# Two transformer layers: sliding-window attention with mLSTM, then forgetting attention

A Trainium2 kernel in Tile, and a series of changes to it. Each change is traced through the code, then its result is given.

Weights stream through `raw` tiles by `nc.sync` DMA and are split into `hi` and `lo` tiles, six slots each. `gemm` then issues three matmuls per weight tile and row block into a PSUM accumulator. PSUM is divided into two pools of four banks, `pa` and `pm`. In layer 0 each attention group is a Python generator; `next` calls place its steps (scores, copies of the 16-bit halves into `h`, DMA transposes, joins, value matmuls) between parts of the projections, and `split_plain` leaves its result in `mh` and `ml`. Dependencies between engines are tracked in the order in which the code traces the accesses, and a tile waits at its first write until a slot of its tag is released.

## The inputs

The reference program's inputs, by name, type and shape:

~~~text
x: float32 [1, 256, 2048]
norm_mix: float32 [2, 2048]
norm_ffn: float32 [2, 2048]
norm_final: float32 [2048]
w_in_even: float32 [1, 2048, 4616]
w_out_even: float32 [1, 2048, 2048]
swa_sinks: float32 [1, 16]
mlstm_b_i: float32 [1, 4]
mlstm_b_f: float32 [1, 4]
mlstm_head_gain: float32 [1, 1024]
w_in_odd: float32 [1, 2048, 6160]
fox_b_f: float32 [1, 16]
w_out_odd: float32 [1, 2048, 2048]
w_gate: float32 [2, 2048, 5632]
w_up: float32 [2, 2048, 5632]
w_down: float32 [2, 5632, 2048]
~~~

## The kernel

This version passes the check below. Parts that the changes do not touch are left out, as marked.

~~~python
from contextlib import ExitStack
import concourse.bass as bass
import concourse.tile as tile
from concourse import mybir
from concourse._compat import with_exitstack
F32 = mybir.dt.float32
BF16 = mybir.dt.bfloat16
F32R = mybir.dt.float32r
U16 = mybir.dt.uint16
AF = mybir.ActivationFunctionType
ALU = mybir.AluOpType
AX = mybir.AxisListType.X
PSUM = bass.MemoryType.PSUM
DRAM = bass.MemoryType.DRAM
P = 128
D = 2048
S = 256
NT = S // P
KT = D // P
FF = 5632
NB = 512
CK = 2
EPS = 1e-5
NEG = -1.0e30
SWA_H, HD, KVH = 16, 64, 4
ML_H, QK, VD = 4, 128, 256
FOX_H, FD = 16, 128
OFF_QS, OFF_KS = 0, 1024
OFF_QM, OFF_KM, OFF_VM, OFF_OM = 1536, 2048, 2560, 3584
CAP = 15.0
FILL = 16
WARM = 12
ORDER = ((0, 0), (0, 1), (1, 2), (0, 3), (1, 4), (0, 5), (1, 6), (0, 7))
DOWN = {
# ... lines 35 to 37 left out
DOWN_END = ((0, 0), (0, 1), (1, 2), (0, 3), (0, 5), (1, 4), (0, 6), (0, 7))
QK_ORDER = ((0, 0), (0, 1), (1, 2), (0, 4), (1, 3), (0, 5), (1, 6), (0, 7))
V_AT = 8
TURN_QK = (0, 1, 2, 3)
SCORES_AT = -1
HEAD_STEPS = ((0, 1), (0, 2), (0, 1, 3), (2, 1), (0, 3), (1, 2), (2, 3))
TURN_AT = (1, 2, 3, 5)
TURN_DOWN = (2, 3, 4, 6)
MID = 6
MID_DOWN = (4, 5, 5)
RAWS = 4
PARTS = (0, 3, 7, 11)
PASS = ((0, 1, 2, 3), (4, 5, 6), (7, 8, 9, 10))
DOWN_TURNED = ((0, 0), (0, 1), (1, 2), (0, 3), (1, 6), (0, 7), (1, 4), (0, 5))
def mixed_of(order):
    return [p for w, p in order if w]
# ... lines 54 to 74 left out
):
    nc = tc.nc
    sp_ = ctx.enter_context(tc.tile_pool(name="split", bufs=1))
    xh = sp_.tile([P, KT, S], F32R, name="xh")
    xl = sp_.tile([P, KT, S], F32R, name="xl")
    mh = sp_.tile([P, KT, S], F32R, name="mh")
    ml = sp_.tile([P, KT, S], F32R, name="ml")
    wp = ctx.enter_context(tc.tile_pool(name="wp", bufs=6))
    wr = ctx.enter_context(tc.tile_pool(name="wr", bufs=4))
    cp = ctx.enter_context(tc.tile_pool(name="cp", bufs=1))
    sm = ctx.enter_context(tc.tile_pool(name="sm", bufs=2))
    fill = ctx.enter_context(tc.tile_pool(name="fill", bufs=1)).tile([P, FILL], F32, name="fill")
    nc.gpsimd.memset(fill[:, 0:8], 0.0)
    pa = ctx.enter_context(tc.tile_pool(name="pa", bufs=4, space=PSUM))
    pm = ctx.enter_context(tc.tile_pool(name="pm", bufs=4, space=PSUM))
    dp = ctx.enter_context(tc.tile_pool(name="dp", bufs=1, space=DRAM))
    warm = cp.tile([P, 1], F32, name="warm")
# ... lines 92 to 94 left out
    gp = early.enter_context(tc.tile_pool(name="gp", bufs=1))
    xc = gp.tile([P, KT, S], F32, name="xc")
    gT = cp.tile([P, 4 * KT], F32, name="gT")
# ... lines 98 to 101 left out
    def load_raw(w, k0, c0, n, pool=wr, bufs=4):
        raw = pool.tile([P, CK, NB], F32, tag="raw", name="raw", bufs=bufs)
        load[0] = nc.sync.dma_start(
            raw[:, :, 0:n], w[k0 * P : (k0 + CK) * P, c0 : c0 + n].rearrange("(k p) n -> p k n", p=P)
        )
        return raw
    wi = w_in_even[0]
    h = cp.tile([P, NT, D], F32, name="h")
# ... lines 110 to 112 left out
    def load_first(k0):
        raw = wr.tile([P, CK, NB], F32, tag="raw", name="raw", bufs=4)
        for a in range(CK):
            k = k0 + a
            load[0] = nc.sync.dma_start(raw[:, a, :], wi[k * P : (k + 1) * P, OFF_KS : OFF_KS + NB])
        firsts.append(raw)
        ahead.append(raw)
# ... lines 120 to 125 left out
    ones = cp.tile([P, P], F32, name="ones")
    nc.gpsimd.memset(ones, 1.0)
    pw = pm.tile([P, 4, P], F32, tag="pm", name="pw")
    for i in range(WARM):
        nc.tensor.matmul(pw[:, i % 4, :], ones, ones, start=True, stop=True)
    ident = cp.tile([P, P], F32, name="ident")
# ... lines 132 to 135 left out
    upper = cp.tile([P, P], F32, name="upper")
# ... lines 137 to 139 left out
    mhalf = cp.tile([P, 8], F32, name="mhalf")
    nc.gpsimd.memset(mhalf, -0.5)
    bias_g = cp.tile([P, 8], F32, name="bias_g")
    sink = cp.tile([P, SWA_H], F32, name="sink")
    bias_f = cp.tile([P, FOX_H], F32, name="bias_f")
    def small_loads():
        nc.sync.dma_start(bias_g[:, 0:4], mlstm_b_i[0].partition_broadcast(P))
        nc.sync.dma_start(bias_g[:, 4:8], mlstm_b_f[0].partition_broadcast(P))
        nc.sync.dma_start(sink, swa_sinks[0].partition_broadcast(P))
        nc.sync.dma_start(bias_f, fox_b_f[0].partition_broadcast(P))
# ... lines 150 to 157 left out
    def load_chunk(w, k0, c0, n):
        raw = ahead.pop(0) if ahead else load_raw(w, k0, c0, n)
        return split_chunk(raw, n, CK if any(raw is f for f in firsts) else 1)
    def split_chunk(raw, n, parts=1):
        hi = wp.tile([P, CK, NB], F32R, tag="hi", name="hi")
        lo = wp.tile([P, CK, NB], F32R, tag="lo", name="lo")
# ... lines 164 to 176 left out
    def new_acc():
        return [pa.tile([P, NB], F32, tag="acc", name="acc") for _ in range(NT)]
    def run_due(todo, step):
        while todo and todo[0][0] <= step:
            with tc.issue_after(latest[0].ins):
                todo.pop(0)[1]()
    def gemm(acc, lhs, w, c0, n, k_from, k_to, k_all, skew=1, halves=None):
        k0 = k_from
        while k0 < k_to:
            last = k_to == k_all and k0 + skew * CK >= k_all
            chunks = [load_chunk(w, kc, c0, n) for kc in range(k0, k_all if last else k0 + CK, CK)]
            order = [(i, t) for i in range(len(chunks) * CK) for t in range(NT)]
            if last:
                order.sort(key=lambda it: it[1])
            order = [(i, t, acc[t], 0, n, 0) for i, t in order]
            if last and halves:
                head = [it for it in order if it[1] < NT - 1]
                end = [it[0] for it in order if it[1] == NT - 1]
                order = head + [
                    (i, NT - 1, half, a * n // 2, (a + 1) * n // 2, k0) for a, half in enumerate(halves) for i in end
                ]
            for i, t, bank_, c0_, c1_, begins in order:
                k = k0 + i
                hi, lo = (c[:, i % CK, c0_:c1_] for c in chunks[i // CK])
                ah, al = lhs(k)
                ts = slice(t * P, (t + 1) * P)
                o = bank_[:, 0 : c1_ - c0_]
                ends = k == k_all - 1 or bool(halves and t == NT - 1 and not last and k == k_all - skew * CK - 1)
                nc.tensor.matmul(o, ah[:, ts], hi, start=(k == begins), stop=False)
                nc.tensor.matmul(o, ah[:, ts], lo, start=False, stop=False)
                last_mm[0] = nc.tensor.matmul(o, al[:, ts], hi, start=False, stop=ends)
            k0 += len(chunks) * CK
    def x_of(k):
        return xh[:, k, :], xl[:, k, :]
    def m_of(k):
        return mh[:, k, :], ml[:, k, :]
    def project(w, c0, n):
        acc = new_acc()
        gemm(acc, x_of, w, c0, n, 0, KT, KT)
        return acc
    sums = {}
    def square_sum(key, n):
        if n == 0:
            sums[key] = sm.tile([P, NT, 4], F32, tag="ss", name="ss")
        for t in range(NT):
            junk = sm.tile([P, NB], BF16, tag="junk", name="junk", bufs=1)
# ... lines 223 to 225 left out
    def rstd(key):
        tot = sm.tile([P, NT], F32, tag="tot", name="tot")
        nc.vector.reduce_sum(tot, sums[key], axis=AX)
        nc.vector.tensor_scalar(tot, tot, 1.0 / D, EPS, op0=ALU.mult, op1=ALU.add)
        r = sm.tile([P, NT], F32, tag="r", name="r")
# ... lines 231 to 242 left out
    def turn_planes(turned, flat):
        if len(turned) == 1:
            nc.sync.dma_start_transpose(turned[0], flat.rearrange("p b n -> p (b n)"))
            return
        for b in range(2):
            nc.sync.dma_start_transpose(turned[b], flat[:, b, :])
    def join_planes(cb, turned):
        for b in range(2):
            one = turned[b] if len(turned) == 2 else turned[0][:, 8 * b : 8 * b + 8, :]
            nc.scalar.copy(
                cb[:, :, b].rearrange("p (k t q) -> p k t q", k=4, t=NT), one.rearrange("p (t k) q -> p k t q", t=NT)
            )
    def turn_scaled(room, idx, n, extra=None):
        hu = h[:, :, n * NB : (n + 1) * NB].bitcast(U16).rearrange("p t (n b) -> p t n b", b=2)
        flat, turned, ct = room.turn_tiles(n % 2)
        for b in range(2):
            nc.scalar.copy(flat[:, b, :].rearrange("p (t n) -> p t n", t=NT), hu[:, :, :, b])
        def start():
            with tc.issue_after(load[0].ins):
                turn_planes(turned, flat)
# ... lines 263 to 278 left out
                def copies(full, half=half, pair=pair):
                    for i in range(2):
                        g = gT[:, idx * KT + 2 * pair + i : idx * KT + 2 * pair + i + 1]
                        nc.scalar.mul(full[:, i, :], cols[:, 2 * half + i, :], g)
                sums_of(room, extra[0][:, m, :, :], extra[1][:, m, :, :], copies)
        return start, join
    def split_plain(dst_h, dst_l, src):
        last_split[0] = nc.scalar.copy(dst_h, src)
        nc.vector.tensor_tensor(out=dst_l, in0=src, in1=dst_h.bitcast(F32), op=ALU.subtract)
    def add_out(acc, n):
        for t in range(NT):
            o = h[:, t, n * NB : (n + 1) * NB]
            nc.vector.tensor_tensor(out=o, in0=acc[t], in1=o, op=ALU.add)
    def transpose_many(dst, srcs, ps=(pm, "pm")):
        m = len(srcs)
        pt = ps[0].tile([P, 4, P], F32, tag=ps[1], name="ptm")
        for i, s_ in enumerate(srcs):
            nc.tensor.transpose(pt[:, i, :], s_, ident)
        nc.vector.tensor_copy(dst, pt[:, 0:m, :])
    def attention(sp, q_of, k_of, v_of, dv, scale, bias0, bias1, k_tile, sinks=None, negc=None, s=None, ps=((pm, "pm"), (pm, "pm")), flats=None):
        if s is None:
            whole = sp.tile([P, 4, 3 * P], F32, tag="s", name="s", bufs=2)
            s = [whole[:, a:4:2, :] for a in range(2)]
        for half in range(2):
            hs = slice(half, 4, 2)
            p0 = ps[half][0].tile([P, 2, P], F32, tag=ps[half][1], name="p0")
# ... lines 305 to 310 left out
            p1 = ps[half][0].tile([P, 2, S], F32, tag=ps[half][1], name="p1")
# ... lines 312 to 318 left out
        mx = sm.tile([P, NT, 4], F32, tag="mx", name="mx")
# ... lines 320 to 322 left out
        neg = sm.tile([P, NT, 4], F32, tag="neg", name="neg")
        den = sm.tile([P, NT, 4], F32, tag="den", name="den")
# ... lines 325 to 339 left out
        if sinks is not None:
            es = sm.tile([P, NT, 4], F32, tag="es", name="es")
# ... lines 342 to 344 left out
        rec = sm.tile([P, NT, 4], F32, tag="rec", name="rec")
        nc.vector.reciprocal(rec, den)
        for b in range(NT):
            for j in range(4):
                e = s[j % 2][:, j // 2, parts[b]]
                last_mul[0] = nc.vector.tensor_scalar(e, e, rec[:, b, j : j + 1], None, op0=ALU.mult)
        wide = sinks is None or k_tile < 4
        if sinks is None:
            t01 = sp.tile([P, 6, S], F32, tag="t01", name="t01", bufs=1)
        if flats:
            n = 6 * P
            fu = [f[:, 0:n].bitcast(U16) for f in flats]
            if wide and sinks is not None:
                t01 = sp.tile([P, 6, S], F32, tag="t01", name="t01", bufs=1)
            at = (t01.rearrange("p g s -> p (g s)") if wide else whole.rearrange("p j n -> p (j n)"))
            tu = at.bitcast(U16).rearrange("p (h i q) -> p h i q", h=2, q=P)
            if sinks is not None:
                yield
            for half in range(2):
                su = s[half].bitcast(U16).rearrange("p j (n b) -> p j n b", b=2)
                for b in range(2):
                    to = fu[half][:, b * n : (b + 1) * n].rearrange("p (j n) -> p j n", j=2)
                    if sinks is None or k_tile >= 4:
                        nc.scalar.copy(to, su[:, :, :, b])
                    else:
                        nc.vector.tensor_copy(to, su[:, :, :, b])
            yield
            with tc.issue_after(load[0].ins):
                for half in range(2):
                    nc.sync.dma_start_transpose(tu[:, half, :, :], fu[half])
            yield
            for half in range(2):
                cb = fu[half].rearrange("p (n b) -> p n b", b=2)
                for b in range(2):
                    nc.scalar.copy(cb[:, :, b].rearrange("p (i q) -> p i q", q=P), tu[:, half, 6 * b : 6 * b + 6, :])
            joined = [f[:, 0:n].rearrange("p (j n) -> p j n", j=2) for f in flats]
            yield
            per = P // dv
            pool, tag = (pa, "acc") if sinks is None else (pm, "pm")
            for q in range(0, 4 // per, 2):
                po = pool.tile([P, 2, S], F32, tag=tag, name="po")
                for i in range(2):
                    for u in range(per):
                        j = (q + i) * per + u
                        o, e = po[u * dv : (u + 1) * dv, i, :], joined[j % 2][:, j // 2, :]
                        nc.tensor.matmul(o, v_of(j, 0), e[:, 0:S], start=True, stop=False)
                        nc.tensor.matmul(o[:, P:S], v_of(j, 1), e[:, S : 3 * P], start=False, stop=True)
                ks = slice(k_tile + q, k_tile + q + 2)
                split_plain(mh[:, ks, :], ml[:, ks, :], po)
            return
        yield
        if sinks is None:
            t0, t1 = t01[:, 0:4, :], t01[:, 4:6, :].rearrange("p a (j q) -> p (a j) q", q=P)
        else:
            t01 = sp.tile([P, 6, S], F32, tag="t01", name="t01", bufs=1)
            t0, t1 = t01[:, 0:4, :], t01[:, 4:6, :].rearrange("p a (j q) -> p (a j) q", q=P)
        for half in range(2):
            pt = pm.tile([P, 2, S], F32, tag="pm", name="pp")
            for jj in range(2):
                j = 2 * half + jj
                for b in range(NT):
                    nc.tensor.transpose(pt[:, jj, b * P : (b + 1) * P], s[j % 2][:, j // 2, b * P : (b + 1) * P], ident)
            nc.scalar.copy(t0[:, 2 * half : 2 * half + 2, :], pt)
        pt = pm.tile([P, 4, P], F32, tag="pm", name="pp1")
        for j in range(4):
            nc.tensor.transpose(pt[:, j, :], s[j % 2][:, j // 2, 2 * P : 3 * P], ident)
        nc.vector.tensor_copy(t1, pt)
        def pv(po, j):
            nc.tensor.matmul(po, v_of(j, 0), t0[:, j, :], start=True, stop=False)
            nc.tensor.matmul(po[:, P : 2 * P], v_of(j, 1), t1[:, j, :], start=False, stop=True)
        yield
        per = P // dv
        for q in range(0, 4 // per, 2):
            po = pm.tile([P, 2, S], F32, tag="pm", name="po")
            for i in range(2):
                for u in range(per):
                    pv(po[u * dv : (u + 1) * dv, i, :], (q + i) * per + u)
            ks = slice(k_tile + q, k_tile + q + 2)
            split_plain(mh[:, ks, :], ml[:, ks, :], po)
    def run_next(pending):
        if pending:
            with tc.issue_after(latest[0].ins):
                pending.pop(0)()
    def out_proj(w, idx, key, extra, room, begun=None, lead=0):
        last = KT - 4
        pending = []
        if lead:
            second = [new_acc() for _ in range(2)]
            gemm(second[0], m_of, w, 2 * NB, NB, 0, lead, KT)
        for n0 in (0, 2):
            if n0 == 0 and begun:
                accs = begun
            else:
                accs = second if lead else [new_acc() for _ in range(2)]
            for i in range(2):
                if n0:
                    for k0 in range(0, last, 4):
                        if i or k0 >= lead:
                            gemm(accs[i], m_of, w, (n0 + i) * NB, NB, k0, k0 + 4, KT)
                        if (k0 or lead) if i else k0 >= lead:
                            run_next(pending)
                gemm(accs[i], m_of, w, (n0 + i) * NB, NB, last, KT, KT)
                add_out(accs[i], n0 + i)
                pending += turn_scaled(room, idx, n0 + i, extra)
                square_sum(key, n0 + i)
            if n0 == 0:
                pending = pending[0::2] + pending[1::2]
        return pending
    def three(o, ah, al, hi, lo, start, stop):
        nc.tensor.matmul(o, ah, hi, start=start, stop=False)
        nc.tensor.matmul(o, ah, lo, start=False, stop=False)
        nc.tensor.matmul(o, al, hi, start=False, stop=stop)
    def bank(par, name):
        return pm.tile([P, NB], F32, tag="pm", name=name) if par else pa.tile([P, NB], F32, tag="acc", name=name)
    class Room:
        def __init__(self, pool, raws=RAWS, two=None):
            self.pool, self.raws, self.two_ = pool, raws, two
        def raw(self, m, w, k0, c0):
            if self.two_ and m == 0:
                return load_raw(w, k0, c0, NB)
            return load_raw(w, k0, c0, NB, self.pool, self.raws)
        def t4(self):
            return self.pool.tile([P, 2, NB], F32, tag="t4", name="t4", bufs=1)
        def two(self):
            if self.two_:
                self.two_.append(self.two_.pop(0))
                if self.two_[-1] is None:
                    return [wp.tile([P, CK, NB], F32R, tag=tag, name=tag) for tag in ("hi", "lo")]
                return self.two_[-1]
            return [self.pool.tile([P, 2, NB], F32R, tag=tag, name=tag, bufs=2) for tag in ("ht", "lt")]
        def c(self):
            return self.pool.tile([P, 4, NB], F32, tag="c", name="c", bufs=1)
        def tmp(self, shape, name):
            return self.pool.tile(shape, F32, tag="tmp", name=name, bufs=2)
        def turn_tiles(self, odd):
            if odd:
                a, b, ct = (self.pool.tile([P, 2 * NB], F32, tag="raw", name="turn", bufs=self.raws) for _ in range(3))
# ... lines 482 to 486 left out
            turned = [self.pool.tile([P, 8, P], U16, tag="tmp", name="turned", bufs=2) for _ in range(2)]
            return flat, turned, c[:, 0:2, :].rearrange("p a n -> p (a n)")
    class Inside(Room):
        def __init__(self, pool, raws, two, at):
            super().__init__(pool, raws, two)
            self.at, self.turn = at, 0
        def t4(self):
            return self.at[:, 1, 0 : 2 * NB].rearrange("p (a n) -> p a n", a=2)
        def c(self):
            return self.at[:, 0, :].rearrange("p (a n) -> p a n", a=4)
# ... lines 497 to 512 left out
    def pair_group(room, par, lhs, sums, mats, order, todo=(), row=lambda k: k, late=None):
# ... lines 514 to 518 left out
        for pos, (kind, pair) in enumerate(order):
# ... lines 520 to 540 left out
            with ExitStack() as held:
# ... lines 542 to 548 left out
                hu = wp.tile([P, CK, NB], F32R, tag="hi", name="hi")
                lu = wp.tile([P, CK, NB], F32R, tag="lo", name="lo")
# ... lines 551 to 577 left out
    def ffn(layer, fp, room, pending, sx, sd, key, idx_next=None, key_next=None, finish=None, then=None):
        r = rstd(key)
        def sums_x(pair):
            j = mixed_of(ORDER).index(pair)
            return sx[0][:, j, :, :], sx[1][:, j, :, :]
        par, todo = 0, list(zip(TURN_AT, pending))
        pending = []
        for part, (g0, g1) in enumerate(zip(PARTS, PARTS[1:])):
# ... lines 586 to 588 left out
            for g in PASS[part]:
# ... lines 590 to 605 left out
                turned = [fp.tile([P, 8, P], U16, tag="tmp", name="turned") for _ in range(2)]
# ... lines 607 to 628 left out
            def sums_d(pair):
                j = pair // 2 - 1
                return sd[0][:, j, :, :], sd[1][:, j, :, :]
            def close(acc, n):
                if not end:
                    add_out(acc, n)
                elif idx_next is None:
                    finish(acc, n, gf)
                else:
                    add_out(acc, n)
                    pending.extend(turn_scaled(room, idx_next, n))
                    if n < 2:
                        square_sum(key_next, n)
            gf = None
            wd = w_down[layer][4 * g0 * P : 4 * g1 * P, :]
            for n0 in (0, 2):
                if end and idx_next is None and n0 == 2:
                    for n in (2, 3):
                        acc = new_acc()
                        halves = [pm.tile([P, NB // 2], F32, tag="pm", name="half") for _ in range(2)] if n == 3 else None
# ... lines 649 to 665 left out
                todo = []
                pending = []
                if end and idx_next is None:
                    gf = [fp.tile([P, CK, NB], F32, tag="raw", name="gf", bufs=RAWS) for _ in range(2)]
# ... lines 670 to 674 left out
                for m in range(2):
                    for t in range(NT):
                        o = h[:, t, (n0 + m) * NB : (n0 + m + 1) * NB]
                        nc.vector.tensor_tensor(out=o, in0=c[:, 2 * m + t, :], in1=o, op=ALU.add)
                for m in range(2):
                    close(plain[m], n0 + m)
        if then:
            then(pending[0::2] + pending[1::2])
    def close_layer(layer, w_out, idx, key, begun=None, **rest):
        with tc.tile_pool(name=f"fp{layer}", bufs=2) as fp:
            nd = max(len(mixed_of(o)) for o in DOWN.values())
            sd = [fp.tile([P, nd, 4, P], F32R, name=f"sd{i}", bufs=1) for i in range(2)]
            room = Room(fp)
            pending = out_proj(w_out, idx, key, sx, room, begun, 0 if layer else 4)
            ffn(layer, fp, room, pending, sx, sd, key, **rest)
    def free_halves():
        return [[m[:, k : k + 4, :].rearrange("p (a b) s -> p a (b s)", a=2) for m in (mh, ml)] for k in (8, 12)]
    def fold(plain, c, scales):
        for m in range(2):
            for t in range(NT):
                o, f = c[:, 2 * m + t, :], scales[m][:, t : t + 1]
                nc.scalar.mul(o, o, f)
                nc.vector.scalar_tensor_tensor(out=o, in0=plain[m][t], scalar=f, in1=o, op0=ALU.mult, op1=ALU.add)
    acc0 = new_acc()
    for k0, k1 in ((0, 2), (2, 4), (4, 6), (6, 8), (8, 12), (12, 16)):
        with ExitStack() as order:
            if k0:
                order.enter_context(tc.issue_after(latest[0].ins))
            for k in range(k0, k1):
                xh_made.append(nc.scalar.mul(xh[:, k, :], xc[:, k, :], gT[:, k : k + 1]))
        for k in range(k0, k1):
            nc.vector.scalar_tensor_tensor(
                out=xl[:, k, :], in0=xc[:, k, :], scalar=gT[:, k : k + 1], in1=xh[:, k, :].bitcast(F32),
                op0=ALU.mult, op1=ALU.subtract,
            )
        gemm(acc0, x_of, wi, OFF_KS, NB, k0, k1, KT)
        if k0 == 8:
            with tc.issue_after(load[0].ins):
                nc.sync.dma_start(xc[:, 12:16, :], xt[:, 12:16, :])
    early.close()
    acc1 = new_acc()
    for n in range(4):
        gemm(acc1, x_of, wi, OFF_QS, NB, 4 * n, 4 * n + 4, KT)
        if n == 3:
            with tc.issue_after(load[0].ins):
                small_loads()
        with tc.issue_after(load[0].ins):
            nc.sync.dma_start(h[:, :, n * NB : (n + 1) * NB], xv[:, :, n * NB : (n + 1) * NB])
        square_sum("m0", n)
    r = rstd("m0")
    with tc.tile_pool(name="ev", bufs=1) as ev:
        dist = ev.tile([P, S], F32, name="dist")
# ... lines 727 to 733 left out
        gain = ev.tile([P, ML_H * VD], F32, name="gain")
        with tc.issue_after(last_pow[0].ins):
            nc.gpsimd.dma_start(gain, mlstm_head_gain[0].partition_broadcast(P))
        def natural(sp, acc, n, name, scale=r):
            t_ = sp.tile([P, NT, n], F32, tag=name, name=name)
            for t in range(NT):
                nc.scalar.mul(t_[:, t, :], acc[t][:, 0:n], scale[:, t : t + 1])
            return t_
        og = ev.tile([P, NT, ML_H * VD], F32, name="og")
        def gate_out(acc, c0, n):
            for t in range(NT):
                o = og[:, t, c0 : c0 + n]
                nc.scalar.activation(o, acc[t][:, 0:n], AF.Sigmoid, scale=r[:, t : t + 1])
                nc.gpsimd.tensor_tensor(out=o, in0=o, in1=gain[:, c0 : c0 + n], op=ALU.mult)
        with tc.tile_pool(name="sw", bufs=1) as sw:
            nk = KVH * HD
            kd = sw.tile([P, NT, KVH, 2, HD], F32, name="kd")
            vs = sw.tile([P, NT, nk], F32, name="vs")
# ... lines 752 to 758 left out
            ks = sw.tile([P, KVH, S], F32, name="ks")
            def turned(dst, src):
                whole = dst.rearrange("p g s -> p (g s)").bitcast(U16)
                flat = whole.rearrange("p (b n) -> p b n", b=2)
                su = src.bitcast(U16)
                for b in range(2):
                    nc.scalar.copy(flat[:, b, :], su.rearrange("p (n b) -> p n b", b=2)[:, :, b])
                room_ = su.rearrange("p (b i q) -> p b i q", b=2, q=P)
                with tc.issue_after(load[0].ins):
                    turn_planes([room_[:, b, :, :] for b in range(2)], flat)
                cb = whole.rearrange("p (n b) -> p n b", b=2)
                for b in range(2):
                    nc.scalar.copy(
                        cb[:, :, b].rearrange("p (g t q) -> p g t q", g=4, t=NT),
                        room_[:, b, :, :].rearrange("p (t g) q -> p g t q", t=NT),
                    )
                return dst
            turned(ks, kd.rearrange("p t g a d -> p (t g a d)"))
            def queries(qn):
                return turned(sw.tile([P, 4, S], F32, tag="qt", name="qt", bufs=1), qn.rearrange("p t n -> p (t n)"))
            def flats_of(g):
                if g not in (0, 1, 2, 3):
                    return None
                at = (h[:, 0, 0 : 2 * NB], h[:, 0, 2 * NB : 4 * NB]) if g % 2 else (h[:, 1, 0 : 2 * NB], h[:, 1, 2 * NB : 4 * NB])
                return at
            def swa(g, qall):
                qt = qall[:, (g % 2) * 2 : (g % 2) * 2 + 2, :]
                bias = sw.tile([P, 4, S], F32, tag="alibi", name="bias", bufs=2)
                for j in range(4):
                    slope = 2.0 ** (-8.0 * (4 * g + j + 1) / SWA_H)
                    nc.gpsimd.tensor_scalar(bias[:, j, :], dist, -slope, 1.0, op0=ALU.mult, op1=ALU.mult)
                def half_of(j):
                    return slice((j % 2) * HD, (j % 2 + 1) * HD)
                yield from attention(
                    sw,
                    lambda j, b: qt[half_of(j), j // 2, b * P : (b + 1) * P],
                    lambda j: ks[half_of(j), g, :],
                    lambda j, b: vs[:, b, g * HD : (g + 1) * HD],
                    HD,
                    HD**-0.5,
                    bias[:, :, P : 2 * P],
                    bias,
                    2 * g,
                    sinks=sink[:, 4 * g : 4 * g + 4],
                    flats=flats_of(g),
                )
            qn = natural(sw, acc1, NB, "qn")
            qall = queries(qn)
            zero, one = swa(0, qall), swa(1, qall)
            next(zero)
            next(one)
            qacc = project(wi, OFF_QS + NB, NB)
            next(zero)
            next(one)
            qn = natural(sw, qacc, NB, "qn")
            qall = queries(qn)
            tacc, oacc = new_acc(), new_acc()
            c_t, c_o = OFF_OM + 768, OFF_OM + NB
            two, three_ = swa(2, qall), swa(3, qall)
            gemm(tacc, x_of, wi, c_t, 264, 0, 4, KT)
            next(zero)
            gemm(tacc, x_of, wi, c_t, 264, 4, 8, KT)
            next(one)
            next(two)
            next(three_)
            next(zero)
            gemm(tacc, x_of, wi, c_t, 264, 8, KT, KT)
            next(zero, None)
            next(one)
            gemm(oacc, x_of, wi, c_o, 256, 0, 4, KT)
            next(one, None)
            next(two)
            next(three_)
            gemm(oacc, x_of, wi, c_o, 256, 4, 8, KT)
            next(two)
            gemm(oacc, x_of, wi, c_o, 256, 8, KT, KT)
            next(two)
            next(two, None)
            acc = tacc
            gates = ev.tile([P, NT, 8], F32, name="gates")
            for t in range(NT):
# ... lines 840 to 846 left out
            nlf = ev.tile([P, NT, 4], F32, name="nlf")
            with tc.issue_after(last_exp[0].ins):
                nc.scalar.activation(nlf, gates[:, :, 4:8], AF.Exp, scale=-1.0)
            ln_ = nc.scalar.activation(nlf, nlf, AF.Ln, bias=1.0)
            with tc.issue_after(ln_.ins):
                gate_out(oacc, NB, 256)
            oacc = new_acc()
            next(three_)
            gemm(oacc, x_of, wi, OFF_OM, NB, 0, 4, KT)
            next(three_)
            gemm(oacc, x_of, wi, OFF_OM, NB, 4, 6, KT)
            next(three_, None)
            pu = pm.tile([P, NB], F32, tag="pm", name="pu")
            for c in range(NT):
# ... lines 861 to 864 left out
            ut = ev.tile([4, 2 * P + 1], F32, name="ut")
            nc.vector.tensor_copy(ut, pu[0:4, 0 : 2 * P + 1])
            mt = ev.tile([4, S], F32, name="mt")
            edge = ev.tile([4, 42], F32, name="edge")[:, 0:2]
# ... lines 869 to 877 left out
        pn = pm.tile([P, NB], F32, tag="pm", name="pn")
# ... lines 879 to 884 left out
        nat = ev.tile([P, 3, NT, 4], F32, name="nat")
        nc.vector.tensor_copy(nat.rearrange("p a c h -> p (a c h)"), pn[:, 0:24])
        un = ev.tile([P, NT, 4], F32, name="un")
        nc.vector.tensor_tensor(out=un, in0=ig, in1=nat[:, 0, :, :], op=ALU.add)
        ex = ev.tile([P, 4, 4], F32, name="ex")
# ... lines 890 to 894 left out
        scratch_m = dp.tile([ML_H, S], F32, name="scratch_m")
        nc.gpsimd.dma_start(scratch_m, mt)
        with tc.tile_pool(name="mp", bufs=1) as mp:
            s0 = [mp.tile([P, len(mixed_of(QK_ORDER)), 4, P], F32R, name=f"s0{i}") for i in range(2)]
            dt_ = mp.tile([P, ML_H, NT, P], F32, name="dt_")
            qmt, kmt = (mp.tile([P, ML_H, S], F32, name=nm) for nm in ("qmt", "kmt"))
            ce = mp.tile([P, ML_H, VD + 1], F32, name="ce")
            ve = mp.tile([P, NT, ML_H, VD + 1], F32, name="ve")
# ... lines 903 to 916 left out
            def sums_m(pair):
                j = mixed_of(QK_ORDER).index(pair)
                return s0[0][:, j, :, :], s0[1][:, j, :, :]
            gemm(oacc, x_of, wi, OFF_OM, NB, 14, KT, KT)
            gate_out(oacc, 0, NB)
            rq = sm.tile([P, NT], F32, tag="rq", name="rq")
# ... lines 923 to 930 left out
            ):
# ... lines 932 to 934 left out
                for b in range(2):
                    nc.scalar.copy(flat[:, b, :].rearrange("p (t n) -> p t n", t=NT), cu[:, 2 * m : 2 * m + 2, :, b])
                def start(flat=flat, turned=turned):
                    with tc.issue_after(load[0].ins):
                        turn_planes([turned[:, b, :, :] for b in range(2)], flat)
                def join(whole=whole, turned=turned):
                    cb = whole.rearrange("p (n b) -> p n b", b=2)
                    for b in range(2):
                        nc.scalar.copy(
                            cb[:, :, b].rearrange("p (g t q) -> p g t q", g=4, t=NT),
                            turned[:, b, :, :].rearrange("p (t g) q -> p g t q", t=NT),
# ... lines 946 to 948 left out
            qsc = mp.tile([P, ML_H, QK], F32, name="qsc")
            kw = mp.tile([P, ML_H, QK], F32, name="kw")
# ... lines 951 to 953 left out
                nc.vector.tensor_scalar(kw[:, hh, :], km[:, 0, hs], ex[:, 3, hh : hh + 1], None, op0=ALU.mult)
            qst = mp.tile([P, ML_H, P], F32, name="qst")
            def mlstm(hh):
                pc = bank(0, "pc")
                nc.tensor.matmul(pc[:, 0 : VD + 1], kw[:, hh, :], ve[:, 0, hh, :], start=True, stop=True)
                nc.vector.tensor_copy(ce[:, hh, :], pc[:, 0 : VD + 1])
                yield
                hv = mp.tile([P, NT, VD], F32, tag="hv", name="hv", bufs=2)
                st = sm.tile([P, 4, NT], F32, tag="st", name="st")
                for c in range(NT):
                    po = bank(0, "pom")
                    o = po[:, 0 : VD + 1]
                    nc.tensor.matmul(o, dt_[:, hh, c, :], ve[:, c, hh, :], start=True, stop=(c == 0))
                    if c == 1:
                        nc.tensor.matmul(o, qst[:, hh, :], ce[:, hh, :], start=False, stop=True)
                    nc.scalar.activation(st[:, 0, c : c + 1], po[:, VD : VD + 1], AF.Abs)
                    nc.vector.tensor_tensor(
                        out=st[:, 0, c : c + 1], in0=st[:, 0, c : c + 1], in1=ex[:, c, hh : hh + 1], op=ALU.max
                    )
                    nc.vector.reciprocal(st[:, 1, c : c + 1], st[:, 0, c : c + 1])
                    nc.vector.tensor_scalar(hv[:, c, :], po[:, 0:VD], st[:, 1, c : c + 1], None, op0=ALU.mult)
                    junk = sm.tile([P, NB], BF16, tag="junk", name="junk", bufs=1)
                    nc.scalar.activation(junk[:, 0:VD], hv[:, c, :], AF.Square, accum_out=st[:, 2, c : c + 1])
                nc.vector.tensor_scalar(st[:, 2, :], st[:, 2, :], 1.0 / VD, EPS, op0=ALU.mult, op1=ALU.add)
                nc.gpsimd.tensor_tensor(out=st[:, 3, :], in0=st[:, 2, :], in1=mhalf[:, 0:NT], op=ALU.pow)
                for c in range(NT):
                    nc.vector.scalar_tensor_tensor(
                        out=hv[:, c, :],
                        in0=hv[:, c, :],
                        scalar=st[:, 3, c : c + 1],
                        in1=og[:, c, hh * VD : (hh + 1) * VD],
                        op0=ALU.mult,
                        op1=ALU.mult,
                    )
                k = KT // 2 + 2 * hh
                if hh == 2:
                    flat, turned = (m.rearrange("p g s -> p (g s)") for m in (kw, qst))
                else:
                    flat, turned = (
                        (qmt, kmt)[hh % 3].rearrange("p (a g) s -> p a (g s)", a=2)[:, a, :] for a in range(2)
                    )
                fu = flat.bitcast(U16).rearrange("p (b n) -> p b n", b=2)
                tu = turned.bitcast(U16).rearrange("p (b i q) -> p b i q", b=2, q=P)
                hu = hv.rearrange("p c e -> p (c e)").bitcast(U16).rearrange("p (n b) -> p n b", b=2)
                for b in range(2):
                    nc.scalar.copy(fu[:, b, :], hu[:, :, b])
                yield
                with tc.issue_after(load[0].ins):
                    turn_planes([tu[:, b, :, :] for b in range(2)], fu)
                yield
                cb = flat.bitcast(U16).rearrange("p (n b) -> p n b", b=2)
                for b in range(2):
                    nc.scalar.copy(
                        cb[:, :, b].rearrange("p (i t q) -> p i t q", i=2, t=NT),
                        tu[:, b, :, :].rearrange("p (t i) q -> p i t q", t=NT),
                    )
                split_plain(mh[:, k : k + 2, :], ml[:, k : k + 2, :], flat.rearrange("p (i s) -> p i s", i=2))
            plain, c = pair_group(
                room, 0, x_of, sums_m, [(wi, OFF_VM), (wi, OFF_VM + NB)], QK_ORDER, list(zip(TURN_QK, starts + joins))
            )
            nc.gpsimd.memset(ve[:, :, :, VD : VD + 1], 1.0)
# ... lines 1015 to 1025 left out
                    )
            for n in range(4):
                nc.gpsimd.dma_start(h[:, :, n * NB : (n + 1) * NB], xv[:, :, n * NB : (n + 1) * NB])
            begun0 = [[bank(1, "begun") for _ in range(NT)] for _ in range(2)]
            fillers = [(m, k) for m in range(2) for k in range(0, 8, 2)]
            heads = [mlstm(hh) for hh in range(ML_H)]
            def fill_in(count):
                for _ in range(count):
                    if fillers:
                        m, k = fillers.pop(0)
                        gemm(begun0[m], m_of, w_out_even[0], m * NB, NB, k, k + 2, KT)
            fill_in(1)
            for c in range(NT):
                pq = pa.tile([P, ML_H, P], F32, tag="acc", name="pq")
# ... lines 1040 to 1044 left out
            for step in HEAD_STEPS:
                for hh in step:
                    next(heads[hh], None)
                fill_in(1)
            for m in range(2):
                gemm(begun0[m], m_of, w_out_even[0], m * NB, NB, 8, KT - 4, KT)
                next(heads[3], None)
    late = ctx.enter_context(tc.tile_pool(name="late", bufs=1))
    sx = [late.tile([P, len(mixed_of(ORDER)), 4, P], F32R, name=f"sx{i}") for i in range(2)]
    wi1 = w_in_odd[0]
    VT = 2 * FD
# ... lines 1056 to 1058 left out
    FIRST_ODD = [(0, 0, NB, k) for k in range(0, 8, 2)] + [(1, 14 * FD, VT + FOX_H, k) for k in range(0, 8, 2)]
    FIRST_ODD += [(0, 0, NB, k) for k in (8, 10)]
    def first_values(pending):
        for acc, c0, n, k0 in FIRST_ODD:
            gemm((vacc0, tacc1)[acc], x_of, wi1, c_v + c0, n, k0, k0 + 2, KT)
# ... lines 1064 to 1071 left out
    with tc.tile_pool(name="od", bufs=1) as od:
        def nat1(acc, n, name, bufs=1):
            t_ = od.tile([P, NT, n], F32, tag=name, name=name, bufs=bufs)
            for t in range(NT):
                nc.scalar.mul(t_[:, t, :], acc[t][:, 0:n], r1[:, t : t + 1])
            return t_
# ... lines 1078 to 1081 left out
        fg = od.tile([P, NT, FOX_H], F32, name="fg")
# ... lines 1083 to 1092 left out
        nl = od.tile([P, NT, FOX_H], F32, name="nl")
# ... lines 1094 to 1103 left out
        def sums_q(pair):
            j = mixed.index(pair)
            return sx[0][:, j, :, :], sx[1][:, j, :, :]
        pc = pm.tile([P, NB], F32, tag="pm", name="pcf")
# ... lines 1108 to 1110 left out
        negc = od.tile([P, NT, FOX_H], F32, name="negc")
        nc.vector.tensor_copy(negc.rearrange("p t h -> p (t h)"), pc[:, 0 : 2 * FOX_H])
        pr = pm.tile([P, NB], F32, tag="pm", name="prf")
# ... lines 1114 to 1116 left out
        negct = od.tile([FOX_H, S], F32, name="negct")
        nc.vector.tensor_copy(negct, pr[0:FOX_H, 0:S])
        scratch = dp.tile([FOX_H, S], F32, name="scratch")
        nc.gpsimd.dma_start(scratch, negct)
        last_join = [None]
        def turn_heads(c, places):
            cu = c.bitcast(U16).rearrange("p a (n b) -> p a n b", b=2)
            heads, starts, joins = [], [], []
            for m, turned in enumerate(places):
                a = od.tile([P, 4, S], F32, tag=("qt", "kt")[m], name="heads", bufs=2)
# ... lines 1127 to 1130 left out
                def start(flat=flat, turned=turned):
                    with tc.issue_after(load[0].ins):
                        turn_planes(turned, flat)
# ... lines 1134 to 1144 left out
        def place(tile_):
            v = tile_.bitcast(U16)
            return [v[:, b * 2 * NB : (b + 1) * 2 * NB].rearrange("p (i q) -> p i q", q=P) for b in range(2)]
        def small_places():
            return [od.tile([P, 8, P], U16, tag="tmp", name="turned", bufs=2) for _ in range(2)]
        def attend(i, heads, s, ps, flats=None):
            qt, kt = heads
            cb1 = od.tile([P, 4, S], F32, tag="cb1", name="cb1", bufs=1)
            nc.gpsimd.dma_start(cb1, scratch[4 * i : 4 * i + 4, :].partition_broadcast(P))
            cb0 = od.tile([P, 4, P], F32, tag="cb0", name="cb0", bufs=1)
# ... lines 1155 to 1159 left out
            def v_of(j, b):
                if i == 3 and j >= 2:
                    return vtail[:, b, (j - 2) * FD : (j - 1) * FD]
                return vn[:, b, j * FD : (j + 1) * FD]
# ... lines 1164 to 1178 left out
        def begin(m, k0, k1):
            gemm(begun[m], m_of, w_out_odd[0], m * NB, NB, k0, k1, KT)
        begun = {}
        todo, heads = [], None
        for i in range(4):
# ... lines 1184 to 1188 left out
            if i == 0:
                t0 = od.tile([P, 6, S], F32, tag="t01", name="turn0", bufs=1)[:, 0:4, :]
# ... lines 1191 to 1195 left out
            spare = [
                od.tile([P, CK, NB], F32, tag="raw", name="s", bufs=2)
# ... lines 1198 to 1205 left out
            def values(k0, k1):
                gemm(vacc, x_of, wi1, c_v + i * NB, w, k0, k1, KT)
# ... lines 1208 to 1230 left out
            def values_of(i=i, gen=gen, vacc=vacc):
                next(gen, None)
                vns[i] = nat1(vacc, NB, "vn")
# ... lines 1234 to 1248 left out
    fs = cp.tile([P, NT, 5], F32, name="fs")
    ft = cp.tile([P, 3, NT], F32, name="ft")
    def finish(acc, n, gf, halves=None):
        gn_ = gf[n // CK][:, n % CK, :]
        for t in range(NT):
# ... lines 1254 to 1258 left out
            for a in range(pieces):
# ... lines 1260 to 1262 left out
                junk = sm.tile([P, NB], BF16, tag="junk", name="junk", bufs=1)
# ... lines 1264 to 1286 left out
_INS = [
# ... lines 1288 to 1304 left out
_OUTS = [((1, S, D), "float32")]
def kernel(**inputs):
# ... lines 1307 to 1317 left out
    for name in _INS:
        a = _np.ascontiguousarray(inputs[name])
        arrays[f"in_{name}_dram"] = a
        args.append(
            nc.dram_tensor(f"in_{name}_dram", a.shape, _mybir.dt.from_np(a.dtype), kind="ExternalInput").ap()
        )
    for i, (shape, dtype) in enumerate(_OUTS):
        dt = _mybir.dt.from_np(_np.dtype(dtype))
        args.append(nc.dram_tensor(f"out_{i}_dram", shape, dt, kind="ExternalOutput").ap())
# ... lines 1327 to 1331 left out
~~~

## The check

Each version is built for the chip and then run in the instruction-level simulator with its race detector on. The run must end, and the outputs must be finite and agree with the reference within bounds. A version can fail by a data race (a PSUM bank conflict among them), a semaphore race, a deadlock, NaN or inf, wrong values, a read of memory that it has not written, or a refusal by the build. The simulator fills memory that was never written with NaN and refuses most reads of bytes that still belong to an earlier tile. Tile gives a tile its slot at its first write; tiles of one tag take their slots in the order in which the code first writes them, while other ready work may be reordered; a deadlock over slots is found when the kernel is built.

## Change 1, to the kernel above

~~~diff
--- before.py
+++ after.py
@@ -364,10 +364,10 @@
                 su = s[half].bitcast(U16).rearrange("p j (n b) -> p j n b", b=2)
                 for b in range(2):
                     to = fu[half][:, b * n : (b + 1) * n].rearrange("p (j n) -> p j n", j=2)
-                    if sinks is None or k_tile >= 4:
+                    if sinks is None:
                         nc.scalar.copy(to, su[:, :, :, b])
                     else:
-                        nc.vector.tensor_copy(to, su[:, :, :, b])
+                        nc.scalar.copy(to, su[:, :, :, b])
             yield
             with tc.issue_after(load[0].ins):
                 for half in range(2):
@@ -396,8 +396,8 @@
         if sinks is None:
             t0, t1 = t01[:, 0:4, :], t01[:, 4:6, :].rearrange("p a (j q) -> p (a j) q", q=P)
         else:
-            t01 = sp.tile([P, 6, S], F32, tag="t01", name="t01", bufs=1)
-            t0, t1 = t01[:, 0:4, :], t01[:, 4:6, :].rearrange("p a (j q) -> p (a j) q", q=P)
+            t0 = sp.tile([P, 4, S], F32, tag="t0", name="t0", bufs=1)
+            t1 = sp.tile([P, 4, P], F32, tag="t1", name="t1", bufs=1)
         for half in range(2):
             pt = pm.tile([P, 2, S], F32, tag="pm", name="pp")
             for jj in range(2):
~~~

The change makes the `flats` branch of `attention` take all its plane copies on `nc.scalar`, and gives the branch without `flats`, where `sinks` is given, separate tiles `t0` and `t1` in place of slices of `t01`. Two things are to be checked: whether `nc.scalar.copy` carries every U16 half of `s` into `fu` unchanged and before the transposes, and whether any `swa` group that reaches the new `t0` and `t1` finds room for them in `sw`.

Each `fu[half]` is filled by two copies, one per `b`, and a U16 half is an integer of at most 65535. The page "ScalarE: Activation LUTs" of the Trainium skill gives FP32 as the engine's internal format, and fp32 holds every integer up to 2^24, so each half arrives unchanged. The copies read `s` after the `rec` multiplications on `nc.vector` wrote it, and `nc.sync.dma_start_transpose(tu[:, half, :, :], fu[half])`, one `yield` later, reads `fu`. Both are tracked dependencies and hold across engines, and the copies need nothing of `t01`, so no wait for its one slot leads back to them.

`flats_of` returns None only under `if g not in (0, 1, 2, 3)`. The generators are `swa(0, qall)` to `swa(3, qall)`, so all four have two `flats`, and that branch ends in `return` before the lines with `t0` and `t1`. No group creates a tile of tag `t0` or `t1`, so `sw` needs no room for them. The branch keeps its four `yield`s, and each group still receives five `next` calls, the last of which runs its `split_plain`.

Verdict: it passes the check.

Result: the version passed the check.

## Change 2, on top of change 1

~~~diff
--- before.py
+++ after.py
@@ -348,18 +348,13 @@
             for j in range(4):
                 e = s[j % 2][:, j // 2, parts[b]]
                 last_mul[0] = nc.vector.tensor_scalar(e, e, rec[:, b, j : j + 1], None, op0=ALU.mult)
-        wide = sinks is None or k_tile < 4
         if sinks is None:
             t01 = sp.tile([P, 6, S], F32, tag="t01", name="t01", bufs=1)
         if flats:
             n = 6 * P
             fu = [f[:, 0:n].bitcast(U16) for f in flats]
-            if wide and sinks is not None:
-                t01 = sp.tile([P, 6, S], F32, tag="t01", name="t01", bufs=1)
-            at = (t01.rearrange("p g s -> p (g s)") if wide else whole.rearrange("p j n -> p (j n)"))
+            at = t01.rearrange("p g s -> p (g s)") if sinks is None else whole.rearrange("p j n -> p (j n)")
             tu = at.bitcast(U16).rearrange("p (h i q) -> p h i q", h=2, q=P)
-            if sinks is not None:
-                yield
             for half in range(2):
                 su = s[half].bitcast(U16).rearrange("p j (n b) -> p j n b", b=2)
                 for b in range(2):
@@ -777,7 +772,7 @@
             def queries(qn):
                 return turned(sw.tile([P, 4, S], F32, tag="qt", name="qt", bufs=1), qn.rearrange("p t n -> p (t n)"))
             def flats_of(g):
-                if g not in (0, 1, 2, 3):
+                if g not in (1,):
                     return None
                 at = (h[:, 0, 0 : 2 * NB], h[:, 0, 2 * NB : 4 * NB]) if g % 2 else (h[:, 1, 0 : 2 * NB], h[:, 1, 2 * NB : 4 * NB])
                 return at
@@ -807,33 +802,29 @@
             zero, one = swa(0, qall), swa(1, qall)
             next(zero)
             next(one)
-            qacc = project(wi, OFF_QS + NB, NB)
+            qacc = new_acc()
+            gemm(qacc, x_of, wi, OFF_QS + NB, NB, 0, 8, KT)
+            gemm(qacc, x_of, wi, OFF_QS + NB, NB, 8, 12, KT)
+            next(one)
+            gemm(qacc, x_of, wi, OFF_QS + NB, NB, 12, KT, KT)
             next(zero)
-            next(one)
+            next(zero, None)
             qn = natural(sw, qacc, NB, "qn")
             qall = queries(qn)
             tacc, oacc = new_acc(), new_acc()
             c_t, c_o = OFF_OM + 768, OFF_OM + NB
+            gemm(tacc, x_of, wi, c_t, 264, 0, 4, KT)
+            next(one)
+            next(one, None)
             two, three_ = swa(2, qall), swa(3, qall)
-            gemm(tacc, x_of, wi, c_t, 264, 0, 4, KT)
-            next(zero)
-            gemm(tacc, x_of, wi, c_t, 264, 4, 8, KT)
-            next(one)
             next(two)
             next(three_)
-            next(zero)
-            gemm(tacc, x_of, wi, c_t, 264, 8, KT, KT)
-            next(zero, None)
-            next(one)
+            gemm(tacc, x_of, wi, c_t, 264, 4, KT, KT)
             gemm(oacc, x_of, wi, c_o, 256, 0, 4, KT)
-            next(one, None)
             next(two)
-            next(three_)
             gemm(oacc, x_of, wi, c_o, 256, 4, 8, KT)
-            next(two)
+            next(two, None)
             gemm(oacc, x_of, wi, c_o, 256, 8, KT, KT)
-            next(two)
-            next(two, None)
             acc = tacc
             gates = ev.tile([P, NT, 8], F32, name="gates")
             for t in range(NT):
@@ -851,7 +842,6 @@
             with tc.issue_after(ln_.ins):
                 gate_out(oacc, NB, 256)
             oacc = new_acc()
-            next(three_)
             gemm(oacc, x_of, wi, OFF_OM, NB, 0, 4, KT)
             next(three_)
             gemm(oacc, x_of, wi, OFF_OM, NB, 4, 6, KT)
~~~

The change keeps the DMA-transpose branch for group 1 only, with `whole` as its target and one `yield` fewer, sends the other groups through TensorE transposes, and reorders the `next` calls. Two things are to be checked: whether each of the four generators receives enough `next` calls to reach its `split_plain`, and whether the single slots of `t0` and `t1` are released by `zero`, then `two`, before their next writer.

Groups 0, 2 and 3 get None from `flats_of`, and their path has two `yield`s, so each needs three calls. `zero` gets one `next` before `qacc`, one after it, and `next(zero, None)`. `two` gets two and `next(two, None)`. `three_` gets one beside `two`, one after the `OFF_OM` part 0 to 4, and `next(three_, None)`. Group 1 has three `yield`s and gets three `next(one)` and `next(one, None)`. All four reach `split_plain`, which fills `mh` rows 0 to 7. Group 1 copies all planes out of `whole` in one step before its transposes overwrite it, and 3072 U16 equal 2 × 12 × 128.

`t0` and `t1` have one slot each, 4096 and 2048 bytes per partition, the 6144 of `t01`, which no group in `sw` creates now. `zero` writes them in its second call and reads them last in its third. The second call of `two` comes later, and its third precedes the second call of `three_`. Every writer waits only on work traced earlier.

Verdict: it passes the check.

Result: the version passed the check.

## Change 3, to the kernel above

~~~diff
--- before.py
+++ after.py
@@ -358,8 +358,6 @@
                 t01 = sp.tile([P, 6, S], F32, tag="t01", name="t01", bufs=1)
             at = (t01.rearrange("p g s -> p (g s)") if wide else whole.rearrange("p j n -> p (j n)"))
             tu = at.bitcast(U16).rearrange("p (h i q) -> p h i q", h=2, q=P)
-            if sinks is not None:
-                yield
             for half in range(2):
                 su = s[half].bitcast(U16).rearrange("p j (n b) -> p j n b", b=2)
                 for b in range(2):
@@ -808,8 +806,6 @@
             next(zero)
             next(one)
             qacc = project(wi, OFF_QS + NB, NB)
-            next(zero)
-            next(one)
             qn = natural(sw, qacc, NB, "qn")
             qall = queries(qn)
             tacc, oacc = new_acc(), new_acc()
@@ -818,21 +814,19 @@
             gemm(tacc, x_of, wi, c_t, 264, 0, 4, KT)
             next(zero)
             gemm(tacc, x_of, wi, c_t, 264, 4, 8, KT)
+            next(zero)
             next(one)
             next(two)
             next(three_)
-            next(zero)
             gemm(tacc, x_of, wi, c_t, 264, 8, KT, KT)
             next(zero, None)
             next(one)
             gemm(oacc, x_of, wi, c_o, 256, 0, 4, KT)
             next(one, None)
             next(two)
-            next(three_)
             gemm(oacc, x_of, wi, c_o, 256, 4, 8, KT)
             next(two)
             gemm(oacc, x_of, wi, c_o, 256, 8, KT, KT)
-            next(two)
             next(two, None)
             acc = tacc
             gates = ev.tile([P, NT, 8], F32, name="gates")
~~~

The change drops the `yield` before the plane copies, so the first `next` of each `swa` generator also fills its `flats`, and removes or moves `next` calls accordingly. Two things are to be checked: whether `two` and `three_` write their `flats` in `h` only after `zero` and `one` have finished with the same halves, and whether each generator still receives enough `next` calls to reach its `split_plain`.

`two` has the same `flats` as `zero`: `h[:, 1, 0 : 2 * NB]` and `h[:, 1, 2 * NB : 4 * NB]`. Without the `yield`, the first `next(two)` traces the plane copies as well as the scores. It stands after the third `next(zero)`, whose joins put the transposed probabilities there, and before `next(zero, None)`, whose matmuls read them as `e[:, 0:S]` and `e[:, S : 3 * P]`. Those matmuls therefore read the planes of `two`. Each plane fills one index `j // 2` of `joined`, and one plane consists of low halves. Paired into fp32 words, mantissa bits stand in the exponent field; one pattern in 256 is all ones, NaN or inf, and each `e[:, 0:S]` holds 128 × 256 words.

The counts are right: three `yield`s, and four calls for each generator. `h[:, 0, :]` holds a second fault. The first `next(three_)` copies its planes there, and the joins of `one` overwrite them before the transposes of `three_`. That reaches matmuls only in `next(three_, None)`, after those of `zero`.

Verdict: it produces NaN or inf.

Result: the version produced NaN or inf.

~~~text
NonfiniteError: h_98 has 55 nan elements, 0.1678466796875%
~~~

## Change 4, on top of change 2

~~~diff
--- before.py
+++ after.py
@@ -434,9 +434,8 @@
             for i in range(2):
                 if n0:
                     for k0 in range(0, last, 4):
-                        if i or k0 >= lead:
-                            gemm(accs[i], m_of, w, (n0 + i) * NB, NB, k0, k0 + 4, KT)
-                        if (k0 or lead) if i else k0 >= lead:
+                        gemm(accs[i], m_of, w, (n0 + i) * NB, NB, k0, k0 + 4, KT)
+                        if k0 or i == 0:
                             run_next(pending)
                 gemm(accs[i], m_of, w, (n0 + i) * NB, NB, last, KT, KT)
                 add_out(accs[i], n0 + i)
@@ -680,7 +679,7 @@
             nd = max(len(mixed_of(o)) for o in DOWN.values())
             sd = [fp.tile([P, nd, 4, P], F32R, name=f"sd{i}", bufs=1) for i in range(2)]
             room = Room(fp)
-            pending = out_proj(w_out, idx, key, sx, room, begun, 0 if layer else 4)
+            pending = out_proj(w_out, idx, key, sx, room, begun)
             ffn(layer, fp, room, pending, sx, sd, key, **rest)
     def free_halves():
         return [[m[:, k : k + 4, :].rearrange("p (a b) s -> p a (b s)", a=2) for m in (mh, ml)] for k in (8, 12)]
~~~

The change calls `out_proj` without `lead` for both layers and simplifies the conditions around its `gemm` and `run_next` calls. Two things are to be checked: whether every accumulator in `accs` for `n0 == 2` is started at k 0 and covers all of `KT` exactly once, and whether the new positions of the `pending` steps let `turn_tiles` reuse the tiles of `room` without a circular wait.

With `lead` 0, `accs` for `n0 == 2` is `[new_acc() for _ in range(2)]`, four tiles for the four slots of `pa`. For each `i` the loop takes `k0` 0, 4 and 8, and the call from `last` to `KT` takes 12 to 15. `start=(k == begins)` with `begins` 0 is true at k 0 and `ends` at k 15, so all 16 k tiles are added once. For layer 1, whose `lead` was already 0, the old conditions reduce to the new ones.

After `n0 == 0`, `pending` holds start 0, start 1, join 0, join 1. At `i` 0 three steps run, ending with join 0; then `turn_scaled` for n 2 appends two. At `i` 1 the steps at `k0` 4 and 8 run join 1 and start 2. Join 2, start 3 and join 3 are returned. `room.turn_tiles(n % 2)` pairs n 2 with n 0 and n 3 with n 1. Join 0 is traced before the plane copies of n 2, and join 1 before those of n 3, so every reuse waits only on earlier work.

Verdict: it passes the check.

Result: the version passed the check.

## Change 5, to the kernel above

~~~diff
--- before.py
+++ after.py
@@ -364,10 +364,7 @@
                 su = s[half].bitcast(U16).rearrange("p j (n b) -> p j n b", b=2)
                 for b in range(2):
                     to = fu[half][:, b * n : (b + 1) * n].rearrange("p (j n) -> p j n", j=2)
-                    if sinks is None or k_tile >= 4:
-                        nc.scalar.copy(to, su[:, :, :, b])
-                    else:
-                        nc.vector.tensor_copy(to, su[:, :, :, b])
+                    nc.scalar.copy(to, su[:, :, :, b])
             yield
             with tc.issue_after(load[0].ins):
                 for half in range(2):
~~~

The change moves the plane copies of groups 0 and 1 in `attention` from `nc.vector.tensor_copy` to `nc.scalar.copy`, so every group uses ScalarE. Two things are to be checked: whether `nc.scalar.copy` carries every U16 half of `s` into `fu` bit for bit, and whether the copies stay ordered after the `rec` multiplications and before `dma_start_transpose` without a circular wait over `t01`.

`su` and `to` are both U16, so each copied value is an integer of at most 65535. The page "ScalarE: Activation LUTs" of the Trainium skill gives FP32 as the internal format, and fp32 represents every integer up to 2^24 exactly. All halves reach `fu` bit for bit.

The `rec` multiplications write `e`, a slice of the bytes that the copies read, and the transposes read `fu` one `yield` later; both orders are tracked dependencies between engines. `t01` has one slot. The third `next(zero)` writes it by transposes, and the fourth reads it in the joins. The transposes of `one`, in its third call, need the slot and wait for those joins. The joins wait for the transposes of `zero`, which wait for the plane copies of its second call. The copies of `one` now stand on ScalarE ahead of these joins, but they need `s` and `h[:, 0, :]` and nothing of `t01`. The chain runs from the copies of `zero` to the transposes of `one` and does not return.

Verdict: it passes the check.

Result: the version passed the check.

## Change 6, to the kernel above

~~~diff
--- before.py
+++ after.py
@@ -954,14 +954,14 @@
                 nc.vector.tensor_scalar(kw[:, hh, :], km[:, 0, hs], ex[:, 3, hh : hh + 1], None, op0=ALU.mult)
             qst = mp.tile([P, ML_H, P], F32, name="qst")
             def mlstm(hh):
-                pc = bank(0, "pc")
+                pc = pm.tile([P, NB], F32, tag="pm", name="pc")
                 nc.tensor.matmul(pc[:, 0 : VD + 1], kw[:, hh, :], ve[:, 0, hh, :], start=True, stop=True)
                 nc.vector.tensor_copy(ce[:, hh, :], pc[:, 0 : VD + 1])
                 yield
                 hv = mp.tile([P, NT, VD], F32, tag="hv", name="hv", bufs=2)
                 st = sm.tile([P, 4, NT], F32, tag="st", name="st")
                 for c in range(NT):
-                    po = bank(0, "pom")
+                    po = pm.tile([P, NB], F32, tag="pm", name="pom")
                     o = po[:, 0 : VD + 1]
                     nc.tensor.matmul(o, dt_[:, hh, c, :], ve[:, c, hh, :], start=True, stop=(c == 0))
                     if c == 1:
@@ -1026,7 +1026,7 @@
                     )
             for n in range(4):
                 nc.gpsimd.dma_start(h[:, :, n * NB : (n + 1) * NB], xv[:, :, n * NB : (n + 1) * NB])
-            begun0 = [[bank(1, "begun") for _ in range(NT)] for _ in range(2)]
+            begun0 = [new_acc() for _ in range(2)]
             fillers = [(m, k) for m in range(2) for k in range(0, 8, 2)]
             heads = [mlstm(hh) for hh in range(ML_H)]
             def fill_in(count):
~~~

The change exchanges the PSUM pools in the mLSTM part: `pc` and `pom` move to `pm`, and the four `begun0` accumulators move to `pa`. Two things are to be checked: whether `pq` can get slots of tag `acc` among the first writes of `begun0`, and whether `out_proj` with `lead` 4 can complete `begun0` while the `acc` tiles of `second` wait for slots.

`pa` has four slots of tag `acc`. The first `fill_in(1)` writes `begun0[0]`, two tiles. Then `pq` is made once for each of two `c` and takes the two slots that remain. `fillers` lists four entries for `m` 0 before `(1, 0)`, so `begun0[1]` is first written by the fifth `fill_in(1)`, after the fourth entry of `HEAD_STEPS`. It takes the slots that the two `pq` leave, and no `pq` waits for it. `pc` and `pom` find the four slots of `pm` free of `begun0`.

In `out_proj`, `gemm(second[0], m_of, w, 2 * NB, NB, 0, lead, KT)` is traced while `begun0` holds all four `acc` slots, so its matmuls wait. Its two chunks occupy two of the six `hi` and `lo` slots. The last parts of `begun0`, k 12 to 15, need two chunks per accumulator pair, four in all, which fill the other four. Those matmuls need no new `acc` slot and go ahead as ready work. `add_out(accs[i], n0 + i)` then releases two slots for `second[0]` and two for `second[1]`.

Verdict: it passes the check.

Result: the version passed the check.

## Change 7, on top of change 6

~~~diff
--- before.py
+++ after.py
@@ -364,10 +364,7 @@
                 su = s[half].bitcast(U16).rearrange("p j (n b) -> p j n b", b=2)
                 for b in range(2):
                     to = fu[half][:, b * n : (b + 1) * n].rearrange("p (j n) -> p j n", j=2)
-                    if sinks is None or k_tile >= 4:
-                        nc.scalar.copy(to, su[:, :, :, b])
-                    else:
-                        nc.vector.tensor_copy(to, su[:, :, :, b])
+                    nc.scalar.copy(to, su[:, :, :, b])
             yield
             with tc.issue_after(load[0].ins):
                 for half in range(2):
~~~

The change replaces the engine choice for the plane copies in the `flats` branch of `attention` with `nc.scalar.copy` for every group. Two things are to be checked: whether `nc.scalar.copy` reproduces every U16 half of `s` exactly in `fu`, and whether the copies of `zero` and `one` can run on ScalarE beside their later join copies without a circular wait over `t01` or the `s` slots.

Every element of `su` is a U16 integer between 0 and 65535, and `to` is a U16 view as well. The page "ScalarE: Activation LUTs" of the Trainium skill states FP32 as what the engine computes in; integers below 2^24 are exact there, so `fu` receives each half of `s` exactly.

ScalarE takes the copies of `zero` and `one` in their second calls and the joins in their fourth calls, so copies precede joins in the code. A copy waits for the `rec` multiplications and for earlier readers of its half of `h`, never for `t01`. The joins of `zero` wait for its transposes, which wait for its copies; only then does the one slot of `t01` pass to the transposes of `one`. Tag `s` has two slots. For groups 0 and 1 the transposes go to `t01`, so the plane copies are the last readers of `whole`. They release the slots that the scores of `two` and `three_` need in their first calls. The PSUM tiles of the mLSTM part are written after these steps, and no edge closes a circle.

Verdict: it passes the check.

Result: the version passed the check.
